# A change to a kernel

A Trainium2 kernel in raw Bass. Each change is traced through the code before it is run; then its result is given, and at the end why.

## The inputs

From the reference program:

~~~python
D_MODEL = 1024
BATCH = 1
SEQ = 256
DEPTH = 2
PLE_DIM = 256
N_EVEN = (DEPTH + 1) // 2
N_ODD = DEPTH // 2
D_FF = 2816
NORM_EPS = 1e-6
LN_EPS = 1e-5
GM_CHUNK = 128
GM_HEADS = 8
GM_HEAD_DIM = 128
GM_WIDTH = GM_HEADS * GM_HEAD_DIM
SSD_HEAD_DIM = 64
SSD_HEADS = 16
SSD_INNER = SSD_HEADS * SSD_HEAD_DIM
SSD_GROUPS = 2
SSD_STATE = 128
SSD_CONV = 4
SSD_CHUNK = 128
SSD_CONV_CH = SSD_INNER + 2 * SSD_GROUPS * SSD_STATE
HYB_IN = 2 * GM_WIDTH + SSD_INNER + SSD_CONV_CH + SSD_HEADS
HYB_OUT = GM_WIDTH + SSD_INNER
MLA_HEADS = 16
MLA_NOPE = 128
MLA_ROPE = 64
MLA_V = 128
MLA_Q_LORA = 256
MLA_KV_LORA = 128
MLA_QK = MLA_NOPE + MLA_ROPE
MLA_IN = MLA_Q_LORA + MLA_KV_LORA + MLA_ROPE
ROPE_BASE = 10000.0
ATTN_BLOCK = 128
kernel_name = "hybrid_gmlp_ssd_mla_macaron"
~~~

The reference program's inputs, by name, type and shape:

~~~text
x: float32 [1, 256, 1024]
p: float32 [2, 1, 256, 256]
positions: int32 [1, 256]
ffn1_pre_g: float32 [2, 1024]
ffn1_w_in: float32 [2, 1024, 5632]
ffn1_w_down: float32 [2, 2816, 1024]
ffn1_post_g: float32 [2, 1024]
mix_pre_g: float32 [2, 1024]
mix_post_g: float32 [2, 1024]
ffn2_pre_g: float32 [2, 1024]
ffn2_w_in: float32 [2, 1024, 5632]
ffn2_w_down: float32 [2, 2816, 1024]
ffn2_post_g: float32 [2, 1024]
ple_pre_g: float32 [2, 1024]
ple_w_gate: float32 [2, 1024, 1024]
ple_w_proj: float32 [2, 256, 1024]
ple_post_g: float32 [2, 1024]
hyb_w_in: float32 [1, 1024, 4624]
gm_ln_g: float32 [1, 1024]
gm_ln_b: float32 [1, 1024]
gm_w_s: float32 [1, 8, 128, 128]
gm_b_s: float32 [1, 8, 128]
ssd_conv_w: float32 [1, 4, 1536]
ssd_conv_b: float32 [1, 1536]
ssd_dt_bias: float32 [1, 16]
ssd_a_log: float32 [1, 16]
ssd_d: float32 [1, 16]
ssd_norm_g: float32 [1, 1024]
hyb_w_out: float32 [1, 2048, 1024]
mla_w_in: float32 [1, 1024, 448]
mla_q_norm_g: float32 [1, 256]
mla_kv_norm_g: float32 [1, 128]
mla_w_uq: float32 [1, 256, 3072]
mla_w_ukv: float32 [1, 128, 4096]
mla_w_out: float32 [1, 2048, 1024]
~~~

## The kernel

This version passes the check below. Parts that the changes do not touch are left out, as marked.

~~~python
from contextlib import ExitStack
import numpy as np
import concourse.bass as bass
from concourse import mybir
D = 1024
SEQ = 256
P = 128
D_FF = 2816
PLE = 256
BANK = 512
UNIT = 2048
RING = 3
KT = D // P
EPS = 1e-6
LN_EPS = 1e-5
CHUNK = 512
FULL = D_FF // CHUNK
FFN_UNITS = 33
GM_W = 1024
# ... lines 20 to 28 left out
N_UNITS = {"ffn": FFN_UNITS, "hyb": 26, "ple": 5, "mla": 15}
def hybrid_trunk(nc, stages, a, out):
# ... lines 31 to 33 left out
    first = {}
    n_units = 0
    for s, (kind, _) in enumerate(stages):
        first[s] = n_units
        n_units += N_UNITS[kind]
    NS = len(stages)
    ctx = ExitStack()
    with ctx:
        base = 16512
        at = [base]
        def place(name, shape, dt=f32, offset=None):
            size = int(np.prod(shape[1:])) * (2 if dt == bf16 else 4)
            if offset is None:
                offset = at[0]
                at[0] += (size + 31) // 32 * 32
            return nc.alloc_sbuf_tensor_at(name, shape, dt, offset=offset)
        raw = place("raw", [P, RING, UNIT])
        WH = place("WH", [P, RING, UNIT], f32r)
        WL = place("WL", [P, RING, UNIT], f32r)
        x_at = at[0]
        XH = place("XH", [P, KT, SEQ], f32r)
        XL = place("XL", [P, KT, SEQ], f32r)
        c_at = at[0]
        CH = place("CH", [P, 16, SEQ], f32r)
        CL = place("CL", [P, 16, SEQ], f32r)
        h = place("h", [P, 2, D])
        PG = place("PG", [P, D])
        QG = place("QG", [P, D])
        hn_at = at[0]
        hn = place("hn", [P, 2, D])
        junk = place("junk", [P, 2, D])
        ident = place("ident", [P, P])
        zeros = place("zeros", [P, BANK], bf16)
        stat = place("stat", [P, 128])
        nhalf = place("nhalf", [P, 8])
        tri = place("tri", [P, P])
# ... lines 70 to 84 stand in the diff
        p_lo = place("p_lo", [P, 2, SEQ], f32r, offset=c_at + 8192 + 4096)
        PS = ctx.enter_context(nc.psum_tensor("PS", [P, 8, BANK], f32))
        A, B, C, T = 0, 1, 2, 3
        def acc(t):
            return PS[:, 4 + 2 * t:6 + 2 * t, :]
        sems = {}
        def sem(name):
            if name not in sems:
# ... lines 93 to 99 stand in the diff
        chains = {"dve_chain": 0, "pool_chain": 0}
        def link(eng, name, ins):
            chains[name] += 1
            ins.then_inc(sem(name), 1)
            eng.wait_ge(sem(name), chains[name])
        def unit_at(n, k, step):
            return n if k is None else k * step + n
        def load_unit(sp, n, k=None, step=0):
            if n >= RING:
                sp.wait_ge(sem("w_hi"), unit_at(n - RING + 1, k, step))
                sp.wait_ge(sem("w_lo"), unit_at(n - RING + 1, k, step))
            if k is None:
                src = a["stream"][n, :, :]
            else:
                src = a["stream"][bass.ds(k * step + n, 1), :, :].rearrange("a p n -> (a p) n")
            sp.dma_start(raw[:, n % RING, :], src).then_inc(sem(f"raw{n % RING}"), 16)
        def split_hi(act, n, k=None, step=0):
# ... lines 117 to 119 left out
            act.wait_ge(sem(f"raw{n % RING}"), rounds if k is None else k * (16 * step // RING) + rounds)
            if n >= RING:
                act.wait_ge(sem("w_used"), unit_at(n - RING + 1, k, step))
            act.activation(WH[:, n % RING, :], raw[:, n % RING, :], ACT.Copy).then_inc(sem("w_hi"), 1)
        def split_lo(dve, n, k=None, step=0):
            if n >= n_units:
                return
            dve.wait_ge(sem("w_hi"), unit_at(n + 1, k, step))
            dve.tensor_tensor(WL[:, n % RING, :], raw[:, n % RING, :], WH[:, n % RING, :],
                              ALU.subtract).then_inc(sem("w_lo"), 1)
        def splitter(eng, split):
            done = [0]
            def split_to(n):
                while done[0] <= n:
                    split(eng, done[0])
                    done[0] += 1
            return done, split_to
        def whole(tile, n):
            return tile[:, n % RING, :]
        def product(pe, out_ap, xh, xl, wh, wl, start, stop):
            pe.matmul(out_ap, xh, wh, start=start, stop=False)
            pe.matmul(out_ap, xl, wh, start=False, stop=False)
            return pe.matmul(out_ap, xh, wl, start=False, stop=stop)
        def tok(t):
            return slice(t * P, (t + 1) * P)
        def lagged(units):
            units = list(units)
            order = [(units[0], 0)]
# ... lines 148 to 154 stand in the diff
            for c in range(2):
                for q in range(2):
# ... lines 157 to 168 stand in the diff
        SQ, RS = 0, 1
        POST_RS, POST_SQ = 2, 3
        def post_factor(s):
# ... lines 172 to 198 stand in the diff
            h_ready(act, s, t)
            act.activation(junk[:, t, :], h[:, t, :], ACT.Square, scale=1.0 / 32, accum_out=col(s, t, SQ))\
               .then_inc(sem("pre_sq"), 1)
# ... lines 202 to 239 stand in the diff
            for a_ in range(2):
                pe.wait_ge(sem("hn_done"), 4 * s + 2 * t + a_ + 1)
                for q in range(4):
                    kt = 4 * a_ + q
                    ins = pe.transpose(PS[:, x_bank(s, t, a_), q * P:(q + 1) * P], hn[:, t, kt * P:(kt + 1) * P],
                                       ident[:, :])
                ins.then_inc(sem("x_tr"), 1)
        def x_there(pe, s, t, a_):
            pe.wait_ge(sem("x_lo"), 4 * s + 2 * t + a_ + 1)
        def x_half(tile, t, a_):
            return tile[:, 4 * a_:4 * a_ + 4, tok(t)]
        def x_psum(s, t, a_):
            return PS[:, x_bank(s, t, a_), :].rearrange("p (k n) -> p k n", n=P)
        def x_high(act, s, t):
            for a_ in range(2):
                act.wait_ge(sem("x_tr"), 4 * s + 2 * t + a_ + 1)
                act.activation(x_half(XH, t, a_), x_psum(s, t, a_), ACT.Copy).then_inc(sem("x_hi"), 1)
        def x_low(dve, s, t):
            for a_ in range(2):
                dve.wait_ge(sem("x_hi"), 4 * s + 2 * t + a_ + 1)
                dve.tensor_tensor(x_half(XL, t, a_), x_psum(s, t, a_), x_half(XH, t, a_), ALU.subtract)\
# ... lines 261 to 267 stand in the diff
                return
            split_to(m + 1)
            x_high(act, s, 0)
            if s:
                post_square(act, s - 1, 1)
            pre_square(act, s, 0)
# ... lines 274 to 304 stand in the diff
                pool.wait_ge(sem("pre_sq"), 2 * s + t + 1)
                inverse_rms(pool, s, t)
            if s:
                pool.wait_ge(sem("post_y"), 4 * s)
            pool.dma_start(PG[:, :], a["post_g"][s, :].partition_broadcast(P)).then_inc(sem("pg"), 16)
            if s + 1 < NS:
                pool.wait_ge(sem("hn_done"), 4 * s + 4)
                pool.dma_start(QG[:, :], a["pre_g"][s + 1, :].partition_broadcast(P)).then_inc(sem("qg"), 16)
        def ffn_chunk_pe(pe, f, s, g, c, k=None, half=False):
# ... lines 314 to 320 left out
            width = CHUNK // 2 if half else CHUNK
            units = 1 if half else 2
            per = KT // units
            pairs = [(j, t) for j in range(2 * units) for t in range(2)]
            for j, t in lagged(range(4)) if start else pairs:
                up, part = j // units, j % units
# ... lines 327 to 329 left out
                pe.wait_ge(sem("w_lo"), unit_at(n + 1, k, 6))
                wh = whole(WH, n).rearrange("p (k n) -> p k n", k=per)
                wl = whole(WL, n).rearrange("p (k n) -> p k n", k=per)
                if start and not up:
                    x_there(pe, s, t, part)
                if up and part == 0 and t == 0 and not start:
                    pe.wait_ge(sem("h_lo"), n1(1))
                if up and part == 0 and t == 1:
                    pe.wait_ge(sem("silu"), n2(0))
                bank = (C, A)[t] if up else (A, B)[t]
                for q in range(per):
                    kt = part * per + q
                    ins = product(pe, PS[:, bank, 0:width], XH[:, kt, tok(t)], XL[:, kt, tok(t)],
                                  wh[:, q, :], wl[:, q, :], kt == 0, kt == KT - 1)
                if t == 1:
                    ins.then_inc(sem("w_used"), 1)
# ... lines 346 to 354 stand in the diff
            for q in range(kts):
                for t in range(2):
                    ins = pe.transpose(PS[:, C + q // 2, (q % 2) * SEQ + t * P:(q % 2) * SEQ + (t + 1) * P],
                                       act_h[:, t, q * P:(q + 1) * P], ident[:, :])
            ins.then_inc(sem("h_tr"), 1)
        def ffn_pe(pe, s):
            f, u = stages[s][1], first[s]
# ... lines 362 to 365 left out
            with pe.Fori(0, FULL - 1) as k:
                n2, n1 = ffn_chunk_pe(pe, f, s, u + 4, 1, k)
                for j in range(2):
                    for t in range(2):
                        ffn_down_pe(pe, u + 8, j, t, k)
                ffn_transpose_pe(pe, n2)
            g = u + 4 + 6 * (FULL - 1)
            n2, n1 = ffn_chunk_pe(pe, f, s, g, FULL, half=True)
            ffn_down_pe(pe, g + 2, 0, 0)
            ffn_down_pe(pe, g + 2, 1, 0)
# ... lines 376 to 384 stand in the diff
            else:
                eng.wait_ge(sem("w_used"), unit_at(n + 1, k, 6))
        def ffn_silu(act, s, f, c, n, k=None, width=CHUNK):
            for t in range(2):
                v = 12 * f + 2 * c + t + 1
                ffn_product_done(act, "gate", f, c, t, n, k)
                if c == 0:
                    act.wait_ge(sem("pre_rs"), 2 * s + t + 1)
                if v > 2:
                    act.wait_ge(sem("acted"), v - 2 if k is None else k * 2 + (v - 2))
                act.activation(sg[:, t, 0:width], PS[:, (A, B)[t], 0:width], ACT.Silu, scale=col(s, t, RS))\
# ... lines 396 to 400 left out
        def ffn_high(act, f, c, k=None, kts=4, high=HH):
# ... lines 402 to 404 left out
        def ffn_low(dve, f, c, k=None, kts=4, high=HH, low=HL):
            v = 6 * f + c + 1
            dve.wait_ge(sem("h_hi"), v if k is None else k + v)
            dve.tensor_tensor(h_tile(low, kts), h_bank(kts), h_tile(high, kts), ALU.subtract)\
# ... lines 409 to 419 left out
        def ffn_act(act, s, done, split_to):
# ... lines 421 to 440 left out
            if s + 1 < NS and stages[s + 1][0] == "ple":
                act.wait_ge(sem("p_loaded"), 16 * (stages[s + 1][1] + 1))
                act.activation(p_hi[:, :, :], p_raw[:, :, :], ACT.Copy).then_inc(sem("p_hi"), 1)
            ffn_high(act, f, FULL, kts=2, high=TH)
            split_to(g + 5)
        def ffn_dve(dve, s, done, split_to):
            f, u = stages[s][1], first[s]
# ... lines 448 to 463 left out
            done[0] = g + 2
            split_to(g + 4)
            ffn_mult(dve, s, f, FULL, g + 1, width=CHUNK // 2)
            if s + 1 < NS and stages[s + 1][0] == "ple":
                dve.wait_ge(sem("p_hi"), stages[s + 1][1] + 1)
                dve.tensor_tensor(p_lo[:, :, :], p_raw[:, :, :], p_hi[:, :, :], ALU.subtract)\
                   .then_inc(sem("p_lo"), 1)
# ... lines 471 to 476 stand in the diff
                    .then_inc(sem("p_loaded"), 16)
        def ple_pe(pe, s):
            i, u = stages[s][1], first[s]
            pe.wait_ge(sem("p_lo"), i + 1)
# ... lines 481 to 519 stand in the diff
        P0, P1, P2, CT = 0, 4, 6, 2
        PAIR = [P0, P1, P2, P0, P2, P0, P1, P2, P0]
        NCH = CONV_CH // P
# ... lines 523 to 528 left out
        o = s_at
        cx = place("cx", [P, NCH, SEQ + 3], offset=o); o += NCH * (SEQ + 3) * 4 + 16
# ... lines 531 to 539 left out
        vt = hn
        gm_g = place("gm_g", [P, GM_W], offset=c_at)
        gm_b = place("gm_b", [P, GM_W], offset=c_at + 4096)
        dt_w = place("dt_w", [P, KT, HEADS], offset=c_at + 16384)
        dt_hi = place("dt_hi", [P, KT, HEADS], f32r, offset=c_at + 16384 + 512)
        dt_lo = place("dt_lo", [P, KT, HEADS], f32r, offset=c_at + 16384 + 1024)
# ... lines 546 to 582 left out
        def hyb_pe(pe, s):
            u = first[s]
            def gemm(idx):
                gemm_free(pe, idx)
                order = lagged(range(2)) if idx == 0 else [(j, t) for j in range(2) for t in range(2)]
                for j, t in order:
# ... lines 589 to 593 left out
                    pe.wait_ge(sem("w_lo"), n + 1)
                    wh = whole(WH, n).rearrange("p (k n) -> p k n", k=4)
                    wl = whole(WL, n).rearrange("p (k n) -> p k n", k=4)
                    for q in range(4):
                        kt = 4 * j + q
                        ins = product(pe, PS[:, PAIR[idx] + t, :], XH[:, kt, tok(t)], XL[:, kt, tok(t)],
                                      wh[:, q, :], wl[:, q, :], kt == 0, kt == KT - 1)
                    if t == 1:
                        ins.then_inc(sem("w_used"), 1)
# ... lines 603 to 659 left out
            def transpose_out(src, t, done):
                for q in range(8):
                    ins = pe.transpose(PS[:, CT + q // 4, (q % 4) * P:(q % 4 + 1) * P],
                                       src[:, t, q * P:(q + 1) * P], ident[:, :])
                ins.then_inc(sem(done), 1)
            def out_unit(j, t):
                if j == 0 and t == 0:
# ... lines 667 to 673 stand in the diff
            gemm(2)
            transpose_conv_input(1)
            gemm(3)
# ... lines 677 to 679 left out
            for t in range(2):
                for kt in range(KT):
                    ins = product(pe, PS[:, P1, t * HEADS:(t + 1) * HEADS], XH[:, kt, tok(t)], XL[:, kt, tok(t)],
                                  dt_hi[:, kt, :], dt_lo[:, kt, :], kt == 0, kt == KT - 1)
# ... lines 684 to 697 left out
            for g in range(2):
                pe.transpose(PS[:, C, g * P:(g + 1) * P], cx[:, 8 + g, 3:3 + P], ident[:, :])
# ... lines 700 to 745 left out
        def hyb_act(act, s, done, split_to):
            u = first[s]
            def evacuate(idx):
                act.wait_ge(sem("w_used"), u + 2 * idx + 2)
# ... lines 750 to 755 left out
                elif idx in V:
# ... lines 757 to 761 left out
                if idx == 0:
                    act.wait_ge(sem("pre_rs"), 2 * s + 2)
                for t in range(2):
                    ins = act.activation(dst[:, t, :], PS[:, PAIR[idx] + t, :], f, scale=col(s, t, RS))
                ins.then_inc(sem("hy_ev"), 1)
            def conv_silu(j):
                act.wait_ge(sem("hy_ca"), j + 1)
                act.activation(cx[:, 4 * j:4 * j + 4, 3:3 + SEQ], ca[:, :, :], ACT.Silu).then_inc(sem("hy_conv"), 1)
# ... lines 770 to 775 left out
            def out_high(t, base, tr, hi):
                act.wait_ge(sem(tr), t + 1)
                act.activation(CH[:, base:base + 8, tok(t)],
                               pair(CT).rearrange("p a (k n) -> p (a k) n", n=P), ACT.Copy).then_inc(sem(hi), 1)
            split_to(u + 2)
            act.wait_ge(sem("hy_dtw"), 16)
# ... lines 782 to 789 stand in the diff
            conv_silu(0)
            evacuate(2)
            split_to(u + 9)
# ... lines 793 to 837 left out
        def hyb_dve(dve, s, done, split_to):
# ... lines 839 to 841 left out
            def conv(j):
# ... lines 843 to 845 left out
                dve.tensor_copy(cx[:, 4 * j:4 * j + 4, 3:3 + SEQ], PS[:, CT:CT + 2, :]
                                .rearrange("p a (k n) -> p (a k) n", n=SEQ)).then_inc(sem("hy_cx"), 1)
                dve.wait_ge(sem("hy_cx"), j + 1)
                if j == 0:
                    dve.wait_ge(sem("hy_pad"), 1)
# ... lines 851 to 888 left out
            def normalise(c):
# ... lines 890 to 903 left out
                if c == 0:
                    dve.wait_ge(sem("hy_gm"), 32)
                chain(dve.tensor_tensor(vt[:, c, :], vt[:, c, :], gm_g[:, :], ALU.mult))
                dve.tensor_tensor(vt[:, c, :], vt[:, c, :], gm_b[:, :], ALU.add).then_inc(sem("hy_v"), 1)
# ... lines 908 to 916 left out
            def out_low(t, base, hi, lo):
                dve.wait_ge(sem(hi), t + 1)
                dve.tensor_tensor(CL[:, base:base + 8, tok(t)], pair(CT).rearrange("p a (k n) -> p (a k) n", n=P),
                                  CH[:, base:base + 8, tok(t)], ALU.subtract).then_inc(sem(lo), 1)
            def gated(t):
                dve.wait_ge(sem("hy_yd"), 2 * t + 2)
                dve.tensor_tensor(xs[:, t, :], flat_pair(P0), xs[:, t, :], ALU.add).then_inc(sem("hy_y"), 1)
# ... lines 924 to 931 left out
            dve.tensor_tensor(dt_lo[:, :, :], dt_w[:, :, :], dt_hi[:, :, :], ALU.subtract).then_inc(sem("hy_dtl"), 1)
# ... lines 933 to 938 left out
            dve.wait_ge(sem("pre_rs"), 2 * s + 2)
# ... lines 940 to 966 left out
            dve.tensor_tensor(DTE, ACS[:, 32:48], ACS[:, 0:HEADS], ALU.subtract).then_inc(sem("hy_dea"), 1)
# ... lines 968 to 1011 left out
                    ins = dve.scalar_tensor_tensor(y, y, GQ[:, 4 + 2 * t + g:5 + 2 * t + g], ng[:, g * BANK:(g + 1) * BANK],
                                                   ALU.mult, ALU.mult)
                ins.then_inc(sem("hy_yn"), 1)
# ... lines 1015 to 1031 stand in the diff
                                                            ALU.add))
                pool.tensor_tensor(RV, RV, nhalf[:, :], ALU.pow).then_inc(sem("hy_rv"), 1)
                if c == 0:
                    pool.wait_ge(sem("hy_v"), 1)
            pool.wait_ge(sem("w_used"), first[s] + 18)
            pool.dma_start(ng[:, :], a["ssd_g"].partition_broadcast(P)).then_inc(sem("hy_ng"), 16)
            pool.wait_ge(sem("hy_ysq"), 4)
            link(pool, "pool_chain", pool.tensor_scalar(GQ[:, 4:8], GQ[:, 0:4], 1.0 / 512, EPS, ALU.mult, ALU.add))
            pool.tensor_tensor(GQ[:, 4:8], GQ[:, 4:8], nhalf[:, 0:4], ALU.pow).then_inc(sem("hy_yrs"), 1)
        HALF = ROPE // 2
        kT = place("kT", [P, HEADS, SEQ], offset=x_at)
        o = s_at
        qT = place("qT", [P, HEADS, SEQ], offset=o); o += 16384
        vv = place("vv", [P, 2, HEADS * VD], offset=o); o += 16384
        qrT = place("qrT", [P, 8, SEQ], offset=o); o += 8192
        krT = place("krT", [P, SEQ], offset=o); o += 1024
# ... lines 1048 to 1051 left out
        qr = hn
        cn = place("cn", [P, 2, BANK], offset=c_at)
        cTH = place("cTH", [P, 3, SEQ], f32r, offset=c_at + 4096)
        cTL = place("cTL", [P, 3, SEQ], f32r, offset=c_at + 4096 + 3072)
        cg = place("cg", [P, Q_LORA + KV_LORA], offset=c_at + 10240)
        ra = place("ra", [P, HEADS, HALF], offset=c_at + 12288)
# ... lines 1058 to 1060 left out
        LSQ, LRS = msm[:, 0:4], msm[:, 4:8]
# ... lines 1062 to 1076 left out
        def mla_pe(pe, s):
            u = first[s]
            for j, t in lagged(range(2)):
                if (j, t) == (0, 1):
                    transpose_x(pe, s, 1)
                pe.wait_ge(sem("w_lo"), u + j + 1)
# ... lines 1083 to 1085 left out
                for q in range(4):
                    kt = 4 * j + q
                    ins = product(pe, PS[:, t, 0:448], XH[:, kt, tok(t)], XL[:, kt, tok(t)],
                                  wh[:, q, 0:448], wl[:, q, 0:448], kt == 0, kt == KT - 1)
                if t == 1:
                    ins.then_inc(sem("w_used"), 1)
# ... lines 1092 to 1109 left out
            pe.wait_ge(sem("w_lo"), u + 3)
            for g in range(2):
# ... lines 1112 to 1114 left out
                ins.then_inc(sem("ml_X" if g == 0 else "w_used"), 1)
            pe.wait_ge(sem("w_lo"), u + 4)
# ... lines 1117 to 1125 left out
            ins.then_inc(sem("w_used"), 1)
            for g in range(2):
                pe.wait_ge(sem("w_lo"), u + 5 + g)
# ... lines 1129 to 1131 left out
                ins.then_inc(sem("w_used"), 1)
            pe.wait_ge(sem("w_lo"), u + 7)
            for t in range(2):
# ... lines 1135 to 1139 left out
                ins.then_inc(sem("w_used" if t else "ml_X"), 1)
# ... lines 1141 to 1147 left out
            def scores(hd):
# ... lines 1149 to 1151 left out
                for t in range(2):
                    n = (t + 1) * P
                    dst = PS[:, hd % 2, t * P:t * P + n]
                    pe.matmul(dst, qT[:, hd, tok(t)], kT[:, hd, 0:n], start=True, stop=False)
                    ins = pe.matmul(dst, qrT[lo:lo + 64, hd // 2, tok(t)], krT[lo:lo + 64, 0:n], start=False, stop=True)
# ... lines 1157 to 1164 left out
            def weighted_values(hd):
# ... lines 1166 to 1168 left out
                lo = (hd % 2) * SEQ
                w = slice(hd * VD, (hd + 1) * VD)
                pe.matmul(PS[:, T, lo:lo + SEQ], vv[:, 0, w], pT[:, hd % 2, 0:SEQ], start=True, stop=False)
                ins = pe.matmul(PS[:, T, lo + P:lo + SEQ], vv[:, 1, w], pT[:, hd % 2, SEQ:3 * P], start=False, stop=True)
# ... lines 1173 to 1179 stand in the diff
            scores(1)
            for j in range(8):
                transpose_probabilities(2 * j)
# ... lines 1183 to 1194 left out
        def group_ready(eng, s, n):
            u = first[s]
            if n == 0:
                eng.wait_ge(sem("ml_X"), 1)
            elif n == 5:
                eng.wait_ge(sem("ml_X"), 2)
            elif n == 7:
                eng.wait_ge(sem("ml_qrt"), 1)
            else:
                eng.wait_ge(sem("w_used"), u + {1: 3, 2: 4, 3: 5, 4: 6, 6: 7}[n])
        def group_part(n, part):
            b = group_bank(n) + 2 * part
            src = PS[:, b:b + 2, :]
# ... lines 1208 to 1216 left out
        def mla_act(act, s, done, split_to):
            u = first[s]
            split_to(u + 2)
            for t in range(2):
                if t == 0:
                    act.wait_ge(sem("ml_in"), 1)
                else:
                    act.wait_ge(sem("w_used"), u + 2)
                act.wait_ge(sem("pre_rs"), 2 * s + t + 1)
                act.activation(junk[:, t, 0:Q_LORA], PS[:, t, 0:Q_LORA], ACT.Square, scale=col(s, t, RS),
                               accum_out=LSQ[:, t:t + 1])
                act.activation(junk[:, t, Q_LORA:Q_LORA + KV_LORA], PS[:, t, Q_LORA:Q_LORA + KV_LORA], ACT.Square,
                               scale=col(s, t, RS), accum_out=LSQ[:, 2 + t:3 + t]).then_inc(sem("ml_sq"), 1)
# ... lines 1230 to 1235 left out
            def empty(n):
                group_ready(act, s, n)
                dst, src = group_part(n, 0)
                act.activation(dst, src, ACT.Copy).then_inc(sem("ml_XA"), 1)
# ... lines 1240 to 1251 left out
            def exponentials(hd):
                act.wait_ge(sem("ml_nm"), hd + 1)
                for t in range(2):
                    p = pr[:, hd % 2, t * P:t * P + (t + 1) * P]
                    c = 2 * hd + t
                    ins = act.activation(p, p, ACT.Exp, bias=NMX[:, c:c + 1], scale=SCALE, accum_out=SUM[:, c:c + 1])
# ... lines 1258 to 1265 left out
            for j in range(8):
# ... lines 1267 to 1269 left out
                copy_pT(2 * j + 1)
                if j < 7:
                    exponentials(2 * j + 3)
                act.wait_ge(sem("ml_O"), 2 * j + 2)
                act.activation(CH[:, 2 * j:2 * j + 2, :], PS[:, T, :].rearrange("p (k n) -> p k n", n=SEQ), ACT.Copy)\
                   .then_inc(sem("ml_Ohi"), 1)
                if j:
                    split_to(u + 9 + j)
            split_to(u + 15)
        def mla_dve(dve, s, done, split_to):
            u = first[s]
            def rotate(x, y, t, n, tmp):
                c = cosT[:, t, :].unsqueeze(1).broadcast_to([P, n, HALF])
                sn = sinT[:, t, :].unsqueeze(1).broadcast_to([P, n, HALF])
                w, x_, y_, z_ = (m[:, 0:n, :] for m in tmp)
# ... lines 1285 to 1288 left out
                dve.tensor_tensor(y[:, :, 0, :], w, x_, ALU.subtract)
                return dve.tensor_tensor(y[:, :, 1, :], y_, z_, ALU.add)
# ... lines 1291 to 1293 left out
            for t in range(2):
# ... lines 1295 to 1301 left out
                for twice in range(2):
                    lo = 384 + 64 * twice
                    ins = dve.tensor_scalar(cn[:, t, lo:lo + 64], kr.rearrange("p a h -> p (a h)"), col(s, t, RS), None,
# ... lines 1305 to 1307 left out
            for t in range(2):
                dve.wait_ge(sem("ml_chi"), t + 1)
                dve.tensor_tensor(cTL[:, :, tok(t)], PS[:, C + t, 0:384].rearrange("p (k n) -> p k n", n=P),
                                  cTH[:, :, tok(t)], ALU.subtract).then_inc(sem("ml_clo"), 1)
                dve.tensor_copy(krT[:, tok(t)], PS[:, C + t, 384:512]).then_inc(sem("ml_krT"), 1)
            def empty(n):
                group_ready(dve, s, n)
                dst, src = group_part(n, 1)
                dve.tensor_copy(dst, src).then_inc(sem("ml_XD"), 1)
# ... lines 1317 to 1334 left out
            def maxima(hd):
# ... lines 1336 to 1338 left out
                for t in range(2):
                    c = 2 * hd + t
                    n = (t + 1) * P
                    ins = dve.tensor_tensor_reduce(out=pr[:, hd % 2, t * P:t * P + n], in0=PS[:, hd % 2, t * P:t * P + n],
                                                   in1=cmask[:, 2 * P - n:2 * P], scale=1.0, scalar=-3.0e38, op0=ALU.add,
# ... lines 1344 to 1361 left out
            for j in range(8):
# ... lines 1363 to 1365 left out
                    normalise(2 * j + 2)
                    normalise(2 * j + 3)
                dve.wait_ge(sem("ml_Ohi"), j + 1)
                dve.tensor_tensor(CL[:, 2 * j:2 * j + 2, :], PS[:, T, :].rearrange("p (k n) -> p k n", n=SEQ),
                                  CH[:, 2 * j:2 * j + 2, :], ALU.subtract).then_inc(sem("ml_Olo"), 1)
# ... lines 1371 to 1379 stand in the diff
            link(pool, "pool_chain", pool.tensor_tensor(LRS, LRS, nhalf[:, 0:4], ALU.pow))
            for g in range(2):
                for t in range(2):
                    c = 2 * g + t
                    ins = pool.tensor_scalar(LRS[:, c:c + 1], LRS[:, c:c + 1], col(s, t, RS), None, ALU.mult)
            ins.then_inc(sem("ml_rs"), 1)
        r_at = s_at + 16384
# ... lines 1387 to 1400 left out
        def prelude_pool(pool):
# ... lines 1402 to 1404 left out
            pool.dma_start(inv[:, :], a["inv"].partition_broadcast(P)).then_inc(sem("rope_pos"), 16)
        def prelude_act(act):
# ... lines 1407 to 1410 left out
            act.activation(sh[:, :, :], ang[:, :, :], ACT.Sin, scale=0.5).then_inc(sem("rope_sin"), 1)
        def prelude_dve(dve):
# ... lines 1413 to 1423 left out
            for part in parts:
                chain(dve.scalar_tensor_tensor(ang[:, :, :], turns[:, :, :], -part, ang[:, :, :], ALU.mult, ALU.add))
            dve.tensor_scalar(ang[:, :, :], ang[:, :, :], LIMIT, -LIMIT, ALU.min, ALU.max).then_inc(sem("rope_arg"), 1)
        def prelude_dve_end(dve):
# ... lines 1428 to 1431 left out
            dve.tensor_scalar(cosT[:, :, :], sh[:, :, :], -2.0, 1.0, ALU.mult, ALU.add).then_inc(sem("rope_done"), 1)
        has_mla = any(kind == "mla" for kind, _ in stages)
        PES = {"ffn": ffn_pe, "ple": ple_pe, "hyb": hyb_pe, "mla": mla_pe}
        ACTS = {"ffn": ffn_act, "ple": ple_act, "hyb": hyb_act, "mla": mla_act}
        DVES = {"ffn": ffn_dve, "ple": ple_dve, "hyb": hyb_dve, "mla": mla_dve}
        POOL = {"ffn": ffn_pool, "ple": lambda pool, s: None, "hyb": hyb_pool, "mla": mla_pool}
        block = ctx.enter_context(nc.Block())
        @block.sync
        def _(sp):
            for t in range(2):
                sp.dma_start(h[:, t, :], a["x"][tok(t), :]).then_inc(sem(f"x_loaded{t}"), 16)
                load_unit(sp, t)
            for n in range(2, 2 * RING):
                load_unit(sp, n)
            rounds = (n_units - 2 * RING) // RING
            with sp.Fori(0, rounds) as k:
                for j in range(RING):
                    load_unit(sp, 2 * RING + j, k, RING)
# ... lines 1450 to 1458 stand in the diff
            pool.memset(ident[:, :], 0.0)
            pool.memset(tri[:, :], 1.0)
            pool.memset(cmask[:, :], 0.0)
# ... lines 1462 to 1470 left out
            for s, (kind, _) in enumerate(stages):
                boundary_pool(pool, s)
                POOL[kind](pool, s)
            boundary_pool(pool, NS)
        @block.scalar
        def _(act):
            done, split_to = splitter(act, split_hi)
            split_to(0)
            for s, (kind, _) in enumerate(stages):
                boundary_act(act, s, split_to)
                ACTS[kind](act, s, done, split_to)
            boundary_act(act, NS, split_to)
        @block.vector
        def _(dve):
# ... lines 1485 to 1493 stand in the diff
            for s, (kind, _) in enumerate(stages):
                transpose_x(pe, s, 0)
                PES[kind](pe, s)
# ... lines 1497 to 1500 left out
def ffn_units(w_in, w_down):
    gate, up = w_in[:, :D_FF], w_in[:, D_FF:]
    whole = FULL * CHUNK
# ... lines 1504 to 1509 left out
    for w in (gate, up):
        out.append(units_of(w[:, whole:], 8, CHUNK // 2))
# ... lines 1512 to 1587 left out
~~~

## The check

Each version is built for the chip and then run in the instruction-level simulator with its race detector on. The run must end, and the outputs must be finite and agree with the reference within bounds. A version can fail by a data race, a semaphore race, a deadlock, NaN or inf, wrong values, a read of memory that it has not written, or a refusal by the build. The simulator fills memory that was never written with NaN and refuses most reads of bytes that still belong to an earlier tile.

## Change 1, to the kernel above

~~~diff
--- before.py
+++ after.py
@@ -70,15 +70,15 @@
         cmask = place("cmask", [P, 2 * P])
         cosT = place("cosT", [P, 2, ROPE // 2])
         sinT = place("sinT", [P, 2, ROPE // 2])
-        small = place("small", [P, 256])
+        mark = place("mark", [P, 8])
         s_at = at[0]
         end = 229344
         sg = place("sg", [P, 2, CHUNK], offset=s_at)
         act_h = place("act_h", [P, 2, CHUNK], offset=s_at + 4096)
         HH = place("HH", [P, 4, SEQ], f32r, offset=c_at)
         HL = place("HL", [P, 4, SEQ], f32r, offset=c_at + 4096)
-        TH = place("TH", [P, 2, SEQ], f32r, offset=c_at + 16384)
-        TL = place("TL", [P, 2, SEQ], f32r, offset=c_at + 16384 + 2048)
+        TH = place("TH", [P, 2, SEQ], f32r, offset=s_at + 8192)
+        TL = place("TL", [P, 2, SEQ], f32r, offset=s_at + 8192 + 2048)
         gsb = place("gsb", [P, 2, D], offset=s_at + 8192)
         p_raw = place("p_raw", [P, 2, SEQ], offset=c_at + 8192)
         p_hi = place("p_hi", [P, 2, SEQ], f32r, offset=c_at + 8192 + 2048)
@@ -93,7 +93,7 @@
                 sems[name] = ctx.enter_context(nc.semaphore(name))
             return sems[name]
         for name in ("raw0", "raw1", "raw2", "w_hi", "w_lo", "w_used", "x_loaded0", "x_loaded1", "consts", "pg", "qg",
-                     "out_done", "ple_done", "post_sq", "post_y", "post_rs", "h_new", "pre_sq", "pre_rs", "hn_done",
+                     "out_done", "ple_done", "post_sq", "post_y", "post_rs", "w_lo_pool", "h_new", "pre_sq", "pre_rs", "hn_done",
                      "x_tr", "x_hi", "x_lo", "gate", "silu", "up", "acted", "h_tr", "h_hi", "h_lo",
                      "act_chain", "dve_chain", "pool_chain", "stored"):
             sem(name)
@@ -148,7 +148,7 @@
             for j in range(1, len(units)):
                 order += [(units[j], 0), (units[j - 1], 1)]
             return order + [(units[-1], 1)]
-        def wide(pe, n, t, bank, xh, xl, kt, start, stop, k=None, step=0):
+        def wide(pe, n, t, bank, xh, xl, kt, start, stop, done=None, k=None, step=0):
             pe.wait_ge(sem("w_lo"), unit_at(n + 1, k, step))
             wh = whole(WH, n).rearrange("p (k n) -> p k n", k=2)
             wl = whole(WL, n).rearrange("p (k n) -> p k n", k=2)
@@ -157,12 +157,10 @@
                     ins = product(pe, PS[:, bank + c, :], xh[:, kt + q, tok(t)], xl[:, kt + q, tok(t)],
                                   wh[:, q, c * BANK:(c + 1) * BANK], wl[:, q, c * BANK:(c + 1) * BANK],
                                   start and q == 0, stop and q == 1)
-            return ins
-        def projected(ins, t, last):
-            if t == 1:
-                ins.then_inc(sem("w_used"), 1)
-            elif last:
-                ins.then_inc(sem("out_done"), 1)
+                if (t, c) == (1, 1):
+                    ins.then_inc(sem("w_used"), 1)
+                elif done:
+                    ins.then_inc(sem(done), 1)
         def col(s, t, what):
             c = (2 * s + t) * 8 + what
             return stat[:, c:c + 1]
@@ -172,27 +170,25 @@
             return 0.5 if stages[s][0] == "ffn" else 1.0
         def half(a_):
             return slice(a_ * BANK, (a_ + 1) * BANK)
-        def source(s, t):
+        def source(s, t, b):
+            n = 2 * t + b
             if stages[s][0] == "ple":
-                return gsb[:, t, :], sem("ple_done"), 2 * sum(k == "ple" for k, _ in stages[:s]) + t + 1
-            if t:
-                return acc(t), sem("w_used"), first[s] + N_UNITS[stages[s][0]]
-            return acc(t), sem("out_done"), 1 + sum(k != "ple" for k, _ in stages[:s])
+                return gsb[:, t, half(b)], sem("ple_done"), 4 * sum(k == "ple" for k, _ in stages[:s]) + n + 1
+            if n == 3:
+                return PS[:, 7, :], sem("w_used"), first[s] + N_UNITS[stages[s][0]]
+            return PS[:, 4 + n, :], sem("out_done"), 3 * sum(k != "ple" for k, _ in stages[:s]) + n + 1
         def post_square(act, s, t):
-            src, ready, value = source(s, t)
-            act.wait_ge(ready, value)
-            for b in (1, 0):
+            for b in range(2):
                 if stages[s][0] == "ple":
-                    part = src[:, half(b)]
-                else:
-                    part = src[:, b, :]
-                    if b == 0:
-                        act.wait_ge(sem("post_y"), 4 * s + 2 * t + 1)
-                act.activation(junk[:, t, half(b)], part, ACT.Square, scale=1.0 / 32 / post_factor(s),
+                    ple_sigmoid(act, s, t, b)
+            for b in range(2):
+                src, ready, value = source(s, t, b)
+                act.wait_ge(ready, value)
+                act.activation(junk[:, t, half(b)], src, ACT.Square, scale=1.0 / 32 / post_factor(s),
                                accum_out=col(s, t, POST_SQ + b)).then_inc(sem("post_sq"), 1)
-        def h_ready(eng, s, t):
+        def h_ready(eng, s, t, b=1):
             if s:
-                eng.wait_ge(sem("h_new"), 2 * (s - 1) + t + 1)
+                eng.wait_ge(sem("h_new"), 4 * (s - 1) + 2 * t + b + 1)
             else:
                 eng.wait_ge(sem(f"x_loaded{t}"), 16)
         def pre_square(act, s, t):
@@ -202,38 +198,45 @@
         def inverse_rms(pool, s, t):
             link(pool, "pool_chain", pool.tensor_scalar(col(s, t, RS), col(s, t, SQ), 1.0, EPS, ALU.mult, ALU.add))
             pool.tensor_tensor(col(s, t, RS), col(s, t, RS), nhalf[:, 0:1], ALU.pow).then_inc(sem("pre_rs"), 1)
+        def gained(dve, s, t, b):
+            src, ready, value = source(s, t, b)
+            dve.wait_ge(ready, value)
+            dve.wait_ge(sem("post_sq"), 4 * s + 2 * t + b + 1)
+            if (t, b) == (0, 0):
+                dve.wait_ge(sem("pg"), 16 * (s + 1))
+            dve.tensor_tensor(hn[:, t, half(b)], src, PG[:, half(b)], ALU.mult).then_inc(sem("post_y"), 1)
         def post_inverse_rms(pool, s, t):
+            pool.wait_ge(sem("post_sq"), 4 * s + 2 * t + 2)
             link(pool, "pool_chain", pool.tensor_scalar(col(s, t, POST_RS), col(s, t, POST_SQ), col(s, t, POST_SQ + 1),
                                                         EPS / post_factor(s) ** 2, ALU.add, ALU.add))
             pool.tensor_tensor(col(s, t, POST_RS), col(s, t, POST_RS), nhalf[:, 0:1], ALU.pow)\
                 .then_inc(sem("post_rs"), 1)
-        def gained(dve, s, t):
-            if stages[s][0] == "ple" and t == 1:
-                ple_output(dve, s, 1)
-            src, ready, value = source(s, t)
-            dve.wait_ge(ready, value)
-            if t == 0:
-                dve.wait_ge(sem("pg"), 16 * (s + 1))
+        def update_h(dve, s, t, b):
+            dve.wait_ge(sem("post_y"), 4 * s + 2 * t + b + 1)
+            dve.scalar_tensor_tensor(h[:, t, half(b)], hn[:, t, half(b)], col(s, t, POST_RS), h[:, t, half(b)],
+                                     ALU.mult, ALU.add).then_inc(sem("h_new"), 1)
+        def behind(dve, s, t):
+            if s >= 0:
+                if stages[s][0] == "ple":
+                    ple_product(dve, s, t, 0)
+                    ple_product(dve, s, t, 1)
+                for b in range(2):
+                    gained(dve, s, t, b)
+                dve.wait_ge(sem("post_rs"), 2 * s + t + 1)
+                if t == 1 and s + 1 < NS:
+                    dve.wait_ge(sem("w_lo_pool"), s + 1)
+                    dve.memset(mark[:, :], 0.0).then_inc(sem("w_lo"), 1)
             for b in range(2):
-                if stages[s][0] == "ple":
-                    part = src[:, half(b)]
-                else:
-                    part = src[:, b, :]
-                    if b == 1:
-                        dve.wait_ge(sem("post_sq"), 4 * s + 2 * t + 1)
-                dve.tensor_tensor(hn[:, t, half(b)], part, PG[:, half(b)], ALU.mult).then_inc(sem("post_y"), 1)
-        def update_h(dve, s, t):
-            dve.wait_ge(sem("post_y"), 4 * s + 2 * t + 2)
-            dve.wait_ge(sem("post_rs"), 2 * s + t + 1)
-            dve.scalar_tensor_tensor(h[:, t, :], hn[:, t, :], col(s, t, POST_RS), h[:, t, :], ALU.mult, ALU.add)\
-               .then_inc(sem("h_new"), 1)
-        def normed(dve, s, t):
-            h_ready(dve, s, t)
-            if t == 0:
+                if s >= 0:
+                    update_h(dve, s, t, b)
+                if s + 1 < NS:
+                    normed(dve, s + 1, t, b)
+        def normed(dve, s, t, b):
+            h_ready(dve, s, t, b)
+            if (t, b) == (0, 0):
                 dve.wait_ge(sem("qg"), 16 * (s + 1))
-            for a_ in range(2):
-                dve.tensor_tensor(hn[:, t, half(a_)], h[:, t, half(a_)], QG[:, half(a_)], ALU.mult)\
-                   .then_inc(sem("hn_done"), 1)
+            dve.tensor_tensor(hn[:, t, half(b)], h[:, t, half(b)], QG[:, half(b)], ALU.mult)\
+               .then_inc(sem("hn_done"), 1)
         def x_bank(s, t, a_):
             return (2 * t if t == 0 or stages[s][0] != "ffn" else 4) + a_
         def transpose_x(pe, s, t):
@@ -261,7 +264,7 @@
                    .then_inc(sem("x_lo"), 1)
         def boundary_act(act, s, split_to):
             m = first[s] if s < NS else n_units
-            if s and stages[s - 1][0] != "ple":
+            if s:
                 post_square(act, s - 1, 0)
             if s == NS:
                 post_square(act, s - 1, 1)
@@ -274,31 +277,27 @@
             split_to(m + 2)
             x_high(act, s, 1)
             pre_square(act, s, 1)
-        def boundary_dve(dve, s, split_to):
+        def boundary_dve(dve, s, done, split_to):
             m = first[s] if s < NS else n_units
-            if s:
-                gained(dve, s - 1, 0)
-                update_h(dve, s - 1, 0)
+            behind(dve, s - 1, 0)
             if s == NS:
-                gained(dve, s - 1, 1)
-                update_h(dve, s - 1, 1)
+                behind(dve, s - 1, 1)
                 return
-            normed(dve, s, 0)
             x_low(dve, s, 0)
             if s:
-                gained(dve, s - 1, 1)
-                split_to(m + 1)
-                update_h(dve, s - 1, 1)
-            else:
-                split_to(m + 1)
-            normed(dve, s, 1)
+                done[0] = m + 2
+            behind(dve, s - 1, 1)
             split_to(m + 2)
             x_low(dve, s, 1)
         def boundary_pool(pool, s):
             if s:
-                for t in range(2):
-                    pool.wait_ge(sem("post_sq"), 4 * (s - 1) + 2 * t + 2)
-                    post_inverse_rms(pool, s - 1, t)
+                post_inverse_rms(pool, s - 1, 0)
+                if s < NS:
+                    n = first[s] + 1
+                    pool.wait_ge(sem("w_hi"), n + 1)
+                    pool.tensor_tensor(whole(WL, n), whole(raw, n), whole(WH, n), ALU.subtract)\
+                        .then_inc(sem("w_lo_pool"), 1)
+                post_inverse_rms(pool, s - 1, 1)
             if s == NS:
                 return
             for t in range(2):
@@ -346,9 +345,8 @@
                 elif part == units - 1:
                     ins.then_inc(sem("up" if up else "gate"), 1)
             return n2, n1
-        def ffn_down_pe(pe, g, j, t, k=None, last=False):
-            ins = wide(pe, g + j, t, 4 + 2 * t, HH, HL, 2 * j, False, last, k, 6)
-            projected(ins, t, last)
+        def ffn_down_pe(pe, g, j, t, k=None):
+            wide(pe, g + j, t, 4 + 2 * t, HH, HL, 2 * j, False, False, None, k, 6)
         def ffn_transpose_pe(pe, n2, kts=4):
             for t in range(2):
                 pe.wait_ge(sem("acted"), n2(t))
@@ -376,9 +374,9 @@
             ffn_transpose_pe(pe, n2, 2)
             ffn_down_pe(pe, g + 2, 0, 1)
             pe.wait_ge(sem("h_lo"), n1())
-            projected(wide(pe, g + 4, 0, 4, TH, TL, 0, False, True), 0, True)
+            wide(pe, g + 4, 0, 4, TH, TL, 0, False, True, "out_done")
             ffn_down_pe(pe, g + 2, 1, 1)
-            projected(wide(pe, g + 4, 1, 6, TH, TL, 0, False, True), 1, True)
+            wide(pe, g + 4, 1, 6, TH, TL, 0, False, True, "out_done")
         def ffn_product_done(eng, name, f, c, t, n, k):
             if t == 0:
                 eng.wait_ge(sem(name), unit_at(6 * f + c + 1, k, 1))
@@ -471,6 +469,11 @@
             ffn_low(dve, f, FULL, kts=2, high=TH, low=TL)
             split_to(g + 5)
         def ffn_pool(pool, s):
+            if s + 1 < NS and stages[s + 1][0] == "hyb":
+                hyb_early(pool)
+            if s + 1 < NS and stages[s + 1][0] == "mla":
+                h_ready(pool, s, 1)
+                mla_early(pool)
             if s + 1 < NS and stages[s + 1][0] == "ple":
                 h_ready(pool, s, 1)
                 pool.dma_start(p_raw[:, :, :], a["p_t"][stages[s + 1][1]].rearrange("(k p) n -> p k n", p=P))\
@@ -481,39 +484,30 @@
             for t in range(2):
                 pe.wait_ge(sem("post_sq"), 4 * (s - 1) + 2 * t + 2)
                 pe.wait_ge(sem("post_y"), 4 * (s - 1) + 2 * t + 2)
-                ins = wide(pe, u, t, 4 + 2 * t, p_hi, p_lo, 0, True, True)
-            ins.then_inc(sem("w_used"), 1)
+                wide(pe, u, t, 4 + 2 * t, p_hi, p_lo, 0, True, True)
             for j, t in lagged(range(4)):
                 if (j, t) == (0, 1):
                     transpose_x(pe, s, 1)
                 if j == 0:
                     x_there(pe, s, t, 1)
-                ins = wide(pe, u + 1 + j, t, 2 * t, XH, XL, 2 * j, j == 0, j == 3)
-                if t == 1:
-                    ins.then_inc(sem("w_used"), 1)
-                elif j == 3:
-                    ins.then_inc(sem("ple_gate"), 1)
+                wide(pe, u + 1 + j, t, 2 * t, XH, XL, 2 * j, j == 0, j == 3, "ple_gate" if j == 3 else None)
+        def ple_sigmoid(act, s, t, b):
+            i, n = stages[s][1], 2 * t + b
+            if n < 3:
+                act.wait_ge(sem("ple_gate"), 3 * i + n + 1)
+            else:
+                act.wait_ge(sem("w_used"), first[s] + 5)
+            act.wait_ge(sem("pre_rs"), 2 * s + t + 1)
+            act.activation(gsb[:, t, half(b)], PS[:, n, :], ACT.Sigmoid, scale=col(s, t, RS)).then_inc(sem("ple_sig"), 1)
+        def ple_product(dve, s, t, b):
+            n = 2 * t + b
+            dve.wait_ge(sem("ple_sig"), 4 * stages[s][1] + n + 1)
+            dve.tensor_tensor(gsb[:, t, half(b)], PS[:, 4 + n, :], gsb[:, t, half(b)], ALU.mult)\
+               .then_inc(sem("ple_done"), 1)
         def ple_act(act, s, done, split_to):
-            i, u = stages[s][1], first[s]
-            split_to(u + 5)
-            for t in range(2):
-                if t == 0:
-                    act.wait_ge(sem("ple_gate"), i + 1)
-                    act.wait_ge(sem("pre_rs"), 2 * s + 2)
-                else:
-                    post_square(act, s, 0)
-                    split_to(u + 6)
-                    act.wait_ge(sem("w_used"), u + 5)
-                act.activation(gsb[:, t, :].rearrange("p (a b) -> p a b", a=2), PS[:, 2 * t:2 * t + 2, :],
-                               ACT.Sigmoid, scale=col(s, t, RS)).then_inc(sem("ple_sig"), 1)
+            split_to(first[s] + 5)
         def ple_dve(dve, s, done, split_to):
-            i, u = stages[s][1], first[s]
-            split_to(u + 5)
-            ple_output(dve, s, 0)
-        def ple_output(dve, s, t):
-            dve.wait_ge(sem("ple_sig"), 2 * stages[s][1] + t + 1)
-            g = gsb[:, t, :].rearrange("p (a b) -> p a b", a=2)
-            dve.tensor_tensor(g, acc(t), g, ALU.mult).then_inc(sem("ple_done"), 1)
+            split_to(first[s] + 5)
         for name in ("p_loaded", "p_hi", "p_lo", "ple_gate", "ple_sig"):
             sem(name)
         XBC, Z, V, UU = (0, 1, 2), (3, 4), (5, 6), (7, 8)
@@ -667,7 +661,7 @@
                     pe.wait_ge(sem("hy_mixv"), 2)
                 if j == 4:
                     pe.wait_ge(sem("hy_ylo"), t + 1)
-                projected(wide(pe, u + 18 + j, t, 4 + 2 * t, CH, CL, 2 * j, j == 0, j == 7), t, j == 7)
+                wide(pe, u + 18 + j, t, 4 + 2 * t, CH, CL, 2 * j, j == 0, j == 7, "out_done" if j == 7 else None)
             gemm(0)
             gemm(1)
             transpose_conv_input(0)
@@ -782,8 +776,8 @@
             act.activation(dt_hi[:, :, :], dt_w[:, :, :], ACT.Copy).then_inc(sem("hy_dth"), 1)
             act.wait_ge(sem("hy_small"), 32)
             act.activation(NEGA, ALOG, ACT.Exp).then_inc(sem("hy_al"), 1)
+            split_to(u + 3)
             evacuate(0)
-            split_to(u + 4)
             split_to(u + 5)
             evacuate(1)
             split_to(u + 7)
@@ -1015,17 +1009,20 @@
             for t in range(2):
                 out_low(t, 8, "hy_yhi", "hy_ylo")
             split_to(u + 26)
-        def hyb_pool(pool, s):
-            pool.memset(cx[:, :, 0:3], 0.0).then_inc(sem("hy_pad"), 1)
+        def hyb_early(pool):
             pool.dma_start(dt_w[:, :, :], a["dt_w"]).then_inc(sem("hy_dtw"), 16)
             pool.dma_start(sm[:, 0:68], a["hy_cols"]).then_inc(sem("hy_small"), 16)
             pool.dma_start(sm[:, 68:116], a["hy_rows"].partition_broadcast(P)).then_inc(sem("hy_small"), 16)
             pool.dma_start(wsT[:, :, :], a["gm_w"]).then_inc(sem("hy_ws"), 16)
-            pool.dma_start(gm_g[:, :], a["gm_g"].partition_broadcast(P)).then_inc(sem("hy_gm"), 16)
-            pool.dma_start(gm_b[:, :], a["gm_b"].partition_broadcast(P)).then_inc(sem("hy_gm"), 16)
             pool.wait_ge(sem("hy_ws"), 16)
             pool.tensor_tensor(wsT[:, :, :], wsT[:, :, :], tri[:, :].unsqueeze(1).broadcast_to([P, 8, P]), ALU.mult)\
                 .then_inc(sem("hy_wsm"), 1)
+        def hyb_pool(pool, s):
+            if s == 0:
+                hyb_early(pool)
+            pool.memset(cx[:, :, 0:3], 0.0).then_inc(sem("hy_pad"), 1)
+            pool.dma_start(gm_g[:, :], a["gm_g"].partition_broadcast(P)).then_inc(sem("hy_gm"), 16)
+            pool.dma_start(gm_b[:, :], a["gm_b"].partition_broadcast(P)).then_inc(sem("hy_gm"), 16)
             for c in range(2):
                 pool.wait_ge(sem("hy_mv"), c + 1)
                 link(pool, "pool_chain", pool.tensor_scalar(RV, MV.rearrange("p (h q) -> p h q", q=2)[:, :, 1], LN_EPS, None,
@@ -1173,7 +1170,7 @@
                 ins.then_inc(sem("ml_O"), 1)
             def out_unit(j, t):
                 pe.wait_ge(sem("ml_Olo"), j + 1)
-                projected(wide(pe, u + 7 + j, t, 4 + 2 * t, CH, CL, 2 * j, j == 0, j == 7), t, j == 7)
+                wide(pe, u + 7 + j, t, 4 + 2 * t, CH, CL, 2 * j, j == 0, j == 7, "out_done" if j == 7 else None)
             pe.wait_ge(sem("ml_XA"), 7)
             pe.wait_ge(sem("ml_XD"), 7)
             scores(0)
@@ -1371,9 +1368,12 @@
                 if j:
                     split_to(u + 9 + j)
             split_to(u + 15)
-        def mla_pool(pool, s):
+        def mla_early(pool):
             pool.dma_start(cg[:, 0:Q_LORA], a["q_g"].partition_broadcast(P)).then_inc(sem("ml_cg"), 16)
             pool.dma_start(cg[:, Q_LORA:Q_LORA + KV_LORA], a["kv_g"].partition_broadcast(P)).then_inc(sem("ml_cg"), 16)
+        def mla_pool(pool, s):
+            if s == 0:
+                mla_early(pool)
             pool.wait_ge(sem("ml_sq"), 2)
             pool.tensor_scalar(LRS[:, 0:2], LSQ[:, 0:2], 1.0 / Q_LORA, EPS, ALU.mult, ALU.add)
             link(pool, "pool_chain", pool.tensor_scalar(LRS[:, 2:4], LSQ[:, 2:4], 1.0 / KV_LORA, EPS, ALU.mult, ALU.add))
@@ -1450,9 +1450,10 @@
             for n in range((2 + rounds) * RING, n_units):
                 load_unit(sp, n)
             for t in range(2):
-                h_ready(sp, NS, t)
-                sp.dma_start(out[t * P:(t + 1) * P, :], h[:, t, :]).then_inc(sem("stored"), 16)
-            sp.wait_ge(sem("stored"), 32)
+                for b in range(2):
+                    h_ready(sp, NS, t, b)
+                    sp.dma_start(out[tok(t), half(b)], h[:, t, half(b)]).then_inc(sem("stored"), 16)
+            sp.wait_ge(sem("stored"), 64)
         @block.gpsimd
         def _(pool):
             pool.dma_start(QG[:, :], a["pre_g"][0, :].partition_broadcast(P)).then_inc(sem("qg"), 16)
@@ -1485,9 +1486,9 @@
             done, split_to = splitter(dve, split_lo)
             split_to(0)
             for s, (kind, _) in enumerate(stages):
-                boundary_dve(dve, s, split_to)
+                boundary_dve(dve, s, done, split_to)
                 DVES[kind](dve, s, done, split_to)
-            boundary_dve(dve, NS, split_to)
+            boundary_dve(dve, NS, done, split_to)
         @block.tensor
         def _(pe):
             pe.wait_ge(sem("consts"), 1)
~~~

### Trace

1. The hunks, in order.
 - `small` becomes `mark`, so `s_at` drops; `TH`/`TL` go from c_at+16384 to s_at+8192.
 - New semaphore `w_lo_pool`.
 - `wide` signals per 512-column half; `projected` is gone.
 - `source`, `post_square`, `h_ready`, `gained`, `update_h`, `normed` work by halves.
 - Boundaries: `behind`; Pool computes `WL` of one unit per boundary; PLE's sigmoid and product move into the boundary.
 - `hyb_early`, `mla_early` run in the preceding `ffn_pool`.
 - `hyb_act` splits u+3 before `evacuate(0)`.
 - The final store is four DMAs, `stored` 64.

2. `mark`: 8 fp32 is 32 bytes against 1024, so the allocations after it fall by 992 bytes and space shrinks. No printed line reads `small`. `mark` is only written, by DVE memsets.

3. `TH`/`TL` at s_at+8192: bytes 8192 to 12288. `sg` ends at 4096, `act_h` at 8192, so both are clear. Does `gsb` (8192 to 16384) collide? PLE's last reads of it are the squares and `gained`, both before the following `hn_done`; `TH` is written at that next FFN's end. In the other direction, `ple_sigmoid` waits `ple_gate`, issued by PE after its `TH` matmuls. `cx` covers 0 to 12432: its pad memset is in `hyb_pool`, after `boundary_pool` waited `post_sq` for all four halves, the last of which waited `w_used` for the FFN's last unit. Closed by that wait.

4. `wide`'s counts. For the last unit: (t,c)=(0,0),(0,1),(1,0) increment `out_done`, and (1,1) increments `w_used`. Three per non-PLE stage: with q earlier stages the waits are 3q+1, 3q+2, 3q+3, matching `3 * sum(...) + n + 1`. In PLE, unit u passes no `done` and gives one `w_used`; j==3 gives three `ple_gate`, matched by `3 * i + n + 1`, and n=3 waits `w_used` at first+5. `ffn_down_pe` passes `None, k, 6`, so k and step keep their places.

5. PSUM collisions by halves. Bank 4 may be squared while PE writes 5; different banks are allowed. Do ACT and DVE read one bank together? `gained` waits `post_sq` 4s+2t+b+1, incremented by the square of that very bank. In PLE, sigmoid reads bank n and the product reads 4+n after `ple_sig`. PE finishes matmuls in program order as the Trainium skill's TensorE page states, so `ple_gate` also covers unit u's accumulators. The next stage's transposes into banks 0 and 1 wait `hn_done`, which follows the t=0 sigmoids. Banks 2 and 3, or 4 and 5 for FFN, wait t=1's `hn_done`.

6. Halves of `h` and `hn`. `h_new` is now 4 per stage: `4 * (s - 1) + 2 * t + b + 1`. At s=1, t=1, b=1 that is 4, right. `update_h` of b waits `post_y` 4s+2t+b+1 and follows `post_rs`; `normed` of b then waits that `h_new` before overwriting the same half of `hn`. `pre_square` defaults to b=1, and DVE's h updates carry increments in order, so both halves are there. The store waits each half; four DMAs give 64.

7. Pool's unit. At boundary s≥1, m=first[s], Pool waits `w_hi` m+2, subtracts into slot (m+1)%3, increments `w_lo_pool` to s. DVE in `behind(s-1, 1)` waits s and its memset increments `w_lo`. Is DVE's count exactly m+1 there? FFN ends at `split_to(g + 5)`, g=u+28, thus u+33=m; hyb at u+26, PLE at u+5, MLA at u+15: each is m, so `w_lo`=m+1, and the memset makes m+2. `done[0] = m + 2` skips exactly one unit. `w_lo` still has a single incrementing engine, so no semaphore race.

8. Slot reuse around it. `w_hi` m+2 means ACT waited `w_used` m-1, so unit m-2, the old tenant of the `WL` slot, is consumed. Reloading `raw` waits `w_lo` m+2, after Pool. PE reads `WL` only after that value. All operands are SBUF, legal for GpSimd.

9. Does this deadlock? ACT order: squares t=0, split m+1, `x_high`. Split m+1 needs unit m-2 used, which no boundary action gates. Pool: `post_inverse_rms` 0, subtract, then 1. DVE t=0 needs only the first. PE runs (u,0),(u+1,0) before transposing t=1; unit u+1 needs DVE's memset, which needs t=1 squares on the old accumulators and, from PE's new stage, only the t=0 transposes, which PE issues before (u,0). PLE: PE waits `post_y` for t=1, then w_lo of unit u+2, split before `x_low(1)`. ACT also splits m+2 ahead of `x_high(1)`. ACT's PLE squares wait `ple_done`; DVE issues both products before `gained`. No cycle.

10. s=0 and NS. `behind(-1, t)` does only `normed`, and `split_to(m + 2)` covers m+1. At NS the memset and Pool unit are both skipped, and the last `update_h` still runs.

11. `hyb_early`. `dt_w` lands at c_at+16384, vacated by `TH`; HH/HL end at 8192. It follows `boundary_pool(s)`, so an earlier stage's CL reads have ended. `wsT` and `sm` sit in left-out lines. Could they fall on the rope prelude at s_at+16384, which may be live in the first FFN? The placements and the prelude's call sites are not printed, so this stays open without evidence of overlap. Once-only counts (`hy_dtw` 16, `hy_small` 32, `hy_ws` 16) hold, for the early call and the s==0 call exclude each other.

12. `mla_early`: `cg` takes c_at+10240 to 11776, aliasing `p_hi`. `h_ready(pool, s, 1)` puts it after the previous stage, whose PE reads of `p_hi` precede its outputs. The current FFN uses only c_at to 8192 when MLA follows.

13. `hyb_act`: split u+3 needs `w_used` u+1, i.e. unit u with t=1, whose `x_high(1)` came in the boundary. `evacuate(0)` then waits u+2, which needs no later ACT work. It closes.

14. Weighing: no certain fault appears. The riskiest new access is Pool's write of `WL`, closed by `pool.wait_ge(sem("w_hi"), n + 1)` and DVE's wait on `w_lo_pool`. The residue is the unseen placement of `wsT` and `sm` against the prelude, which would be a race. The forecast is a pass.

Verdict before the run: it passes the check (chance of passing: 77 in 100).

### Result

The version failed with a data race.

~~~text
RaceCondition: Single-core race (core 0)
WRITE(WL_51) without proper synchronization with prior op WRITE(WL_51) which is DVE instruction #652, but this WRITE is only synchronized with DVE instructions through #651.
Prior Instruction I-2506 : DVE TensorTensor wait:S[w_hi]>=147 out=[dt.float32r@WL_51_set+4096:[[6144, 128], [1, 2048]]] in=[dt.float32@raw_49_set+4096:[[6144, 128], [1, 2048]], dt.float32r@WH_50_set+4096:[[6144, 128], [1, 2048]]] op=AluOpType.subtract  update:S[w_lo]++1
Current Instruction I-372 :  PL TensorTensor wait:S[w_hi]>=147 out=[dt.float32r@WL_51_set+4096:[[6144, 128], [1, 2048]]] in=[dt.float32@raw_49_set+4096:[[6144, 128], [1, 2048]], dt.float32r@WH_50_set+4096:[[6144, 128], [1, 2048]]] op=AluOpType.subtract  update:S[w_lo_pool]++1
~~~

## Trying a fix

Both instructions wait `S[w_hi]>=147`, so both compute unit 146; offset 4096 is slot 2, and 146 % 3 = 2. Pool's is `boundary_pool`'s new subtract, with `n = first[s] + 1`, hence m = 145. DVE's is `split_lo`. In `mla_dve`, `split_to(u + 9 + j)` reaches u+16 at j=7. As MLA has 15 units, that is m+1, Pool's unit; the later `split_to(u + 15)` does nothing. Step 7 counted only that last call. The stage list is not printed, but 33+26+33+5+33+15 = 145 likely places this after MLA. Pool's subtract set the race off; the memset would also count 146 twice in `w_lo`. DVE must stop at m. Capping the loop leaves Pool its unit; `mla_act` may keep u+16, since ACT still produces `WH`. The printed closing splits of the other kinds stop at m.

~~~diff
--- before.py
+++ after.py
@@ -1366,5 +1366,5 @@
                 dve.tensor_tensor(CL[:, 2 * j:2 * j + 2, :], PS[:, T, :].rearrange("p (k n) -> p k n", n=SEQ),
                                   CH[:, 2 * j:2 * j + 2, :], ALU.subtract).then_inc(sem("ml_Olo"), 1)
-                if j:
+                if 0 < j < 7:
                     split_to(u + 9 + j)
             split_to(u + 15)
~~~

At j=6 DVE splits u+15 = m and stops, so `w_lo` enters the boundary at m+1 and the memset makes it m+2. Unit m+1 then has Pool as its only writer. MLA's own units end at u+14, so PE waits for nothing that was dropped inside the stage. The risk is a fault in later stages that the race hid, or a left-out split that runs past m in another kind. A pass is likely. Chance of passing: 86 in 100.

The patched version passed the check.

The run confirms that the cap in `mla_dve` cures the fault: unit m+1 has one writer again, and the race hid no later fault that this check sees. The stage order in the first try stays unprinted, and the patched version was not run on a chip. It gives up only DVE's early split in MLA. `mla_act` still reaches u+16, harmlessly, since ACT alone writes `WH`. Guarding the hand-over in `boundary_pool` and `boundary_dve` could also work, but was not run.

## Why change 1 failed

The deciding rule is in the code: Pool's new boundary write needs DVE to arrive having split no further than `first[s]`. Pool's wait on `post_sq` follows PE's output and so DVE's last `ml_Olo`, but not a split issued after it. Before the change only DVE wrote `WL`, and `done` skipped a unit already split.

A chip could be harmed (not run): DVE's own `w_lo` of m+2 lets the loader overwrite `raw` before Pool reads it, and the extra count releases later units early. The Trainium skill's overview calls unsynchronised concurrent access a real hazard.

The trace in hindsight. Step 7 went wrong: "MLA at u+15: each is m, so `w_lo`=m+1". It took the last `split_to` as the furthest one, though the lines directly above it stand in the diff's context under a printed `for j in range(8):`. After MLA `w_lo` was already m+2, and the memset made it m+3. "Skips exactly one unit" is false there.

Step 8's "Reloading `raw` waits `w_lo` m+2, after Pool" falls with it. Its "PE reads `WL` only after that value" is true as a wait but no longer puts PE after Pool, since DVE alone could supply m+2. For the same reason step 9's "unit u+1 needs DVE's memset" is false after MLA. Step 14 named the right access but closed it with waits that do not order Pool after DVE's split.

Step 11's open question about `wsT` and `sm` was no fault in this check: the patched version keeps those early loads and passes.

To carry over. When a change hands one unit of a counted stream to another engine and jumps the counter, evaluate every `split_to` argument in each preceding stage at its loop's last trip; the furthest call, not the last one, sets the counter.
